# A change to a kernel

A Trainium2 kernel in raw Bass. Each change is traced through the code before it is run; then its result is given, and at the end why.

## The inputs

From the reference program:

~~~python
D_MODEL = 1024
BATCH = 1
SEQ = 256
DEPTH = 2
N_EVEN = (DEPTH + 1) // 2
N_ODD = DEPTH // 2
MLSTM_HEADS = 4
MLSTM_HEAD_DIM = 128
MLSTM_W = MLSTM_HEADS * MLSTM_HEAD_DIM
MLSTM_CHUNK = 128
CONV_K = 4
NSA_HEADS = 8
NSA_GROUPS = 2
NSA_HPG = NSA_HEADS // NSA_GROUPS
NSA_HEAD_DIM = 64
NSA_W = NSA_HEADS * NSA_HEAD_DIM
NSA_KV_W = NSA_GROUPS * NSA_HEAD_DIM
CMP_LEN = 32
CMP_STRIDE = 16
CMP_HIDDEN = 128
SEL_BLOCK = 64
SEL_TOPK = 16
WINDOW = 512
Q_BLOCK = 128
ROPE_THETA = 500000.0
ROPE_DIM = NSA_HEAD_DIM // 4
EVEN_MIX_W = MLSTM_W + NSA_W
MLSTM_SPLITS = (MLSTM_W,) * 5 + (MLSTM_HEADS, MLSTM_HEADS)
NSA_SPLITS = (NSA_W,) + (NSA_KV_W,) * 6 + (3 * NSA_HEADS, NSA_W)
MLSTM_COLS = sum(MLSTM_SPLITS)
NSA_COLS = sum(NSA_SPLITS)
EVEN_IN_COLS = MLSTM_COLS + NSA_COLS
HGRN_HEADS = 8
HGRN_HEAD_DIM = 128
HGRN_W = HGRN_HEADS * HGRN_HEAD_DIM
HGRN_CHUNK = 64
ODD_IN_COLS = 4 * HGRN_W
EPS = 1e-6
NEG = -1e30
DEPTH_2 = 1
N_META = 16
BLOCK = 128
HEAD_DIM = 64
D_FF = 2816
def setup_inputs(seed=0):
    out = dict(first_inputs(seed))
    for name, value in second_inputs(seed + 1).items():
        if name != "x":
            out[name + "_2"] = value
    return out
def setup_inputs(seed=0):
    import zlib
    import numpy as np
    out = dict(_drawn_inputs(seed))
    spreads = {}
    factors = {'mlstm_conv_b': 8.0,
     'mlstm_head_norm': 8.0,
     'nsa_q_norm': 8.0,
     'nsa_k_norm': 8.0,
     'cmp_k_pos': 8.0,
     'cmp_v_pos': 3.322,
     'hgrn_head_norm': 4.989,
     'ffn1_norm_2': 7.26,
     'mix_norm_2': 4.452,
     'rwkv_w_up_2': 4.806,
     'rwkv_k_k_2': 200.0,
     'rwkv_k_a_2': 3.846,
     'rwkv_lnx_w_2': 195.586,
     'rwkv_lnx_b_2': 194.794,
     'ffn2_norm_2': 27.916,
     'final_norm_2': 22.902}
    for name, (base, spread) in spreads.items():
        noise = np.random.default_rng([zlib.crc32(name.encode()), seed]).standard_normal(out[name].shape)
        drawn = base * np.exp(spread * noise) if base else spread * noise
        out[name] = __import__('jax').numpy.asarray(drawn.astype(out[name].dtype))
    for name, factor in factors.items():
        out[name] = (out[name] * factor).astype(out[name].dtype)
    return out
~~~

## The kernel

This version passes the check below. Parts that the changes do not touch are left out, as marked.

~~~python
from contextlib import ExitStack
import numpy as np
import concourse.bass as bass
from concourse import mybir
F32 = mybir.dt.float32
F32R = mybir.dt.float32r
BF16 = mybir.dt.bfloat16
U32 = mybir.dt.uint32
ALU = mybir.AluOpType
ACT = mybir.ActivationFunctionType
AX = mybir.AxisListType
P = 128
D = 1024
KT = D // P
T = 256
TM = 16
TT = T + TM
EPS = 1e-6
LNX_EPS = 64e-5
BIG = 1e30
NCMP = 15
FF = 2816
# ... lines 23 to 28 stand in the diff
RW_GROUPS = ((0, 8), (8, 8), (16, 1))
DECAY = float(np.exp(-0.5))
E_UNITS = 35
C_UNITS = 4
H_UNITS = 32
GU_UNITS = 2 * FT
DN_UNITS = FT
P_UNITS = 26
U_E = 0
C_AFTER = 11
U_C = U_E + C_AFTER
U_EO = U_E + E_UNITS + C_UNITS
U_H = U_EO + KT
U_HO = U_H + H_UNITS
U_F1 = U_HO + KT
U_P = U_F1 + GU_UNITS + DN_UNITS
U_PO = U_P + P_UNITS
U_F2 = U_PO + KT
N_UNITS = U_F2 + GU_UNITS + DN_UNITS
E_SMALL, E_KC, E_NQK, E_VSW, E_NZ, E_QK, E_V = 0, 1, 3, 9, 11, 15, 24
E_OZ = (23,) + tuple(range(28, 35))
E_PAIRS = (E_VSW, E_V, E_V + 2)
E_OWNER = "a" * 9 + "vv" + "a" * 4 + "v" * 8 + "a" + "vvvv" + "a" * 7
ATT_AT = {j: p for p, j in enumerate((17, 18, 19, 20, 21, 22, 23, 25, 27))}
CMP_AT = {18: 0, 20: 1}
ML_AT = {j: m for m, j in enumerate(range(28, 33))}
MIX_E = (4, 5, 6, 7, 0, 1, 2, 3)
H_F, H_Q, H_Z0, H_IV, H_Z1 = 0, 8, 16, 17, 25
H_OWNER = "a" * 17 + "v" * 8 + "a" * 7
P_RWKV = [12, 13, 4, 5, 6, 7, 0, 1, 2, 3] + [None] * 12 + [8, 9, 10, 11]
P_STICK = [None] * 10 + [(n, j) for j in range(4) for n in "qkv"] + [None] * 4
P_OWNER = "".join("a" if t is None else "v" for t in P_RWKV)
P_Z = {12: 0, 15: 1, 18: 2, 21: 3}
P_VT = {13: 0, 16: 1, 19: 2, 22: 3}
G_E = 0
G_EO = G_E + E_UNITS
G_H = G_EO + KT
G_HO = G_H + H_UNITS
G_F1 = G_HO + KT
G_P = G_F1 + GU_UNITS + KT
G_PO = G_P + P_UNITS
G_F2 = G_PO + KT
OWNER = (E_OWNER + "v" * KT + H_OWNER + "v" * KT + "v" * (GU_UNITS + KT) + P_OWNER
         + "v" * KT + "v" * (GU_UNITS + KT))
MM_BANKS = 4
def chunk_bank(c):
    return (2, 3, 6, 7)[c]
def drained(owner, g):
    return OWNER[:g + 1].count(owner)
def even_unit(j):
    return U_E + j + (C_UNITS if j >= C_AFTER else 0)
def _offsets(parts):
    at, out = 0, {}
    for name, n in parts:
        out[name] = at
        at += n
    return out, at
VEC, NVEC = _offsets([
    ("norm0", 8), ("norm1", 8), ("ffn1", 8), ("mix", 8), ("ffn2", 8), ("final", 8),
    ("ev_b", 35), ("conv_w", 32), ("conv_b", 8), ("mnorm", 4), ("nqk", 6), ("kcn", 1),
    ("fp_b", 8), ("qp_b", 8), ("z_b", 8), ("lb0", 8), ("lb1", 8), ("hnorm", 8),
    ("mu", 14), ("nmu", 14), ("w0", 4), ("a0", 4), ("k_k", 4), ("k_a", 4), ("r_k", 4), ("lnx_w", 4), ("lnx_b", 4),
    ("kpos", 16), ("vpos", 16)])
ROW, NROW = _offsets([("fbias", 4), ("vs", 128), ("vw", 128), ("v", 512), ("iv", 1024)])
MAT, NMAT = _offsets([("w2k", 64), ("w2v", 64), ("wup", 512), ("gup", 512)])
CST, NCST = _offsets([
    ("ident", 128), ("ones", 128), ("blk", 128), ("nge", 128),
    ("nones", 128), ("rwmask", 192), ("rwtail", 192), ("rlev", 6 * 64), ("rlevt", 64), ("istack", 64),
# ... lines 97 to 99 left out
def constants():
# ... lines 101 to 146 left out
    lev = [((row // (2 * b) == col // (2 * b)) & (row % (2 * b) < b) & (col % (2 * b) >= b)) for b in LEVELS]
    put("hlev", np.concatenate(lev, 1) * 1.0)
# ... lines 149 to 152 left out
    part = [m[np.arange(P) % 64][:, :64] for m in lev[:6]]
# ... lines 154 to 157 left out
def pack(i):
# ... lines 159 to 174 left out
    at = [0]
# ... lines 176 to 197 left out
    rows = np.concatenate([r(512)] + [512 + pair[j] for j in range(4)])
    units(f["ev_w_out"][0][rows])
# ... lines 200 to 292 left out
def program(nc, stream, vec_d, row_d, mat_d, cst_d, x_d, out_d):
    with ExitStack() as ctx:
# ... lines 295 to 297 left out
        def S(name):
            for engine, names in ONCE.items():
                if name in names:
                    name = engine + "_once"
            if name not in sems:
                sems[name] = ctx.enter_context(nc.semaphore(name))
            return sems[name]
# ... lines 305 to 326 left out
        ps = ctx.enter_context(nc.psum_tensor("ps", [P, 8, 512], F32))
# ... lines 328 to 375 left out
        hA = sb("hA", [P, 8, 2, P], at=hg)
# ... lines 377 to 436 left out
        def C(name, n=P, rows=P):
            at = CST[name]
            return cst[0:rows, at:at + n] if at < CST1 else cst1[0:rows, at - CST1:at - CST1 + n]
# ... lines 440 to 476 left out
        def _(pool):
# ... lines 478 to 491 left out
            def decays(lev):
                b = (LEVELS + (P,))[lev - 1]
                n = 8 * T // (2 * b)
                cv = fC.rearrange("p (n w) -> p n w", w=2 * b)
                d = dif[:, (lev - 1) % 2, :].rearrange("p (n w) -> p n w", w=2 * b)
                if lev >= 3:
                    pool.wait_ge(S("lev_qk"), 2 * lev - 2)
                if lev < 8:
# ... lines 500 to 525 left out
            for lev in range(3, 9):
                decays(lev)
# ... lines 528 to 531 left out
        def _(pe):
# ... lines 533 to 562 left out
            def token_pair(u, g, ready):
# ... lines 564 to 567 left out
                for tt in range(2):
                    for k in range(KT):
                        pe.wait_ge(S(ready[0]), ready[1] + k + 1)
                        tok, at = slice(TM + tt * P, TM + tt * P + P), slice(k * P, (k + 1) * P)
# ... lines 572 to 736 left out
                for g in range(2):
                    for i in range(4):
                        m = nc.tensor.transpose(ps[0:NCMP, 6 + g, i * P:(i + 1) * P], pc[:, qt * 8 + 4 * g + i, :], C("ident"))
                m.then_inc(S("cmp_t"), 1)
            def scores(p):
                qt, i = p // 4, p % 4
                nk = P * (qt + 1)
                if p == 0:
                    pe.wait_ge(S("rope_done"), 4)
                else:
                    pe.wait_ge(S("att_exp"), 4 * p)
                for kind in range(2):
                    o = kind * T
                    for g in range(2):
                        mm(ps[:, 4 + g, o:o + nk], nqk[64 * g:64 * g + 64, i, qt * P:(qt + 1) * P],
                           nqk[64 * g:64 * g + 64, 4 + kind, 0:nk], True, False)
                    for g in range(2):
                        m = mm(ps[:, 4 + g, o + nk - P:o + nk], ident_bf[:], later_bf[:], False, True)
                m.then_inc(S("att_s"), 1)
            def blocks(p, turn):
                if p < 4:
                    return [(kind, 0, g) for kind in range(2) for g in range(2)]
                return [(turn, st, g) for st in range(2) for g in range(2)]
            def turned(p, turn):
                t = p if p < 4 else 4 + 2 * (p - 4) + turn
                pe.wait_ge(S("att_p"), p + 1)
                if t:
                    pe.wait_ge(S("att_pt"), t)
                if t <= 2:
                    pe.wait_ge(S("cmp_tc"), t // 2 + 1)
                for n, (kind, st, g) in enumerate(blocks(p, turn)):
                    m = mm(ps[:, 6, n * P:(n + 1) * P], prob[:, p % 2, g, kind * T + st * P:kind * T + (st + 1) * P],
                           diag[:, p % 2, (2 * g + kind) * P:(2 * g + kind + 1) * P])
                m.then_inc(S("att_tr"), 1)
            def outputs(p):
                qt, i = p // 4, p % 4
                if p:
                    pe.wait_ge(S("att_o"), p)
                pe.wait_ge(S("cmp_tc"), qt + 1)
                for g in range(2):
                    at = (qt * 8 + 4 * g + i) * P
                    mm(ps[64 * g:64 * g + 64, 7, 0:P], vct[:, 64 * g:64 * g + 64], pcT[:, at:at + P], True, False)
                for turn in range(qt + 1):
                    t = p if p < 4 else 4 + 2 * (p - 4) + turn
                    pe.wait_ge(S("att_pt"), t + 1)
                    for n, (kind, st, g) in enumerate(blocks(p, turn)):
                        m = mm(ps[64 * g:64 * g + 64, 7, 0:P], vsw[:, kind, st, 64 * g:64 * g + 64], pt[:, t % 2, n * P:(n + 1) * P],
                               False, turn == qt and n >= 2)
                m.then_inc(S("att_av"), 1)
            def project(u0, g0, nth, t0, order=tuple(range(KT))):
                feature_pair(u0, g0, t0, ("mix_split", nth * KT), order)
                for m in range(2, KT):
                    feature_tile(u0 + m, g0 + m, t0, ("mix_split", nth * KT), order)
            def hgrn_in():
                ready = ("norm_h", KT)
                feature_pair(U_H, G_H, TM, ready)
                for j in range(2, H_UNITS):
                    if H_OWNER[j] == "a":
                        feature_tile(U_H + j, G_H + j, TM, ready)
                    elif (j - H_IV) % 2 == 0:
                        token_pair(U_H + j, G_H + j, ready)
            def hgrn():
                for lev in range(9):
                    q = qkl[:, lev % 2, :].rearrange("p (h t w) -> p h t w", h=8, t=2)
                    pe.wait_ge(S("lev_qk"), 2 * lev + 2)
                    if lev < 8:
                        b0 = 4 * ((lev + 1) % 2)
                        if lev == 1:
# ... lines 805 to 811 stand in the diff
                            query = q[:, h, tt, :] if lev else fQ[:, h, tt * P:(tt + 1) * P]
                            m = mm(ps[:, b0 + j // 4, (j % 4) * P:(j % 4 + 1) * P], key, query)
# ... lines 814 to 825 stand in the diff
                    mm(o[:, 0:P], v0, hA[:, h, 0, :])
                    mm(o[:, P:T], v0, hX[:, h, :], True, False)
                    m = mm(o[:, P:T], v1, hA[:, h, 1, :], False, True)
                    if h == 3:
                        m.then_inc(S("hg_o"), 1)
                m.then_inc(S("hg_o2"), 1)
                for j in range(4):
                    if j % 2 == 0:
                        pe.wait_ge(*once(("hg_sq", "hg_sq2")[j // 2]))
                    m = mm(ps[:, j, :], C("ones"), dif[:, 0, j * 512:(j + 1) * 512])
                    if j == 1:
                        m.then_inc(S("hg_ss"), 1)
                m.then_inc(S("hg_ss2"), 1)
            def ffn(tag, u0, g0, first):
                d0 = drained("v", g0 - 1)
                def gate_up(it, f4):
                    for j in range(2 * f4, 2 * f4 + 2):
                        pe.wait_ge(S("w_split"), it * 8 + (u0 + j + 1))
                        pe.wait_ge(S("drained_v"), it * 8 + (d0 + j - 3))
                        s = (u0 + j) % SLOTS
                        for k in range(KT):
                            at = slice(k * P, (k + 1) * P)
                            m = mm3(ps[:, (g0 + j) % MM_BANKS, 0:TT], whi[:, s, at], wlo[:, s, at], aH[:, k, :], aL[:, k, :],
                                    k == 0, k == KT - 1)
                        m.then_inc(S("w_used"), 1)
                feature_pair(u0, g0, 0, ("norm_h", NORMS.index(tag) * KT))
                for f4 in range(1, 4):
                    gate_up(0, f4)
                with pe.Fori(1, FT // 4) as it:
                    for f4 in range(4):
                        gate_up(it, f4)
                for f4 in range(FT % 4):
                    gate_up(FT // 4, f4)
                for m in range(KT):
                    b = bank(g0 + GU_UNITS + m)
                    for k in range(FT):
                        n = m * FT + k
                        u = u0 + GU_UNITS + n // KT
                        if n % KT == 0:
                            wh, wl = weights(u)
                        if m == 0:
                            pe.wait_ge(S("ffn_split"), first + k + 1)
                        last = mm3(ps[:, b, 0:TT], wh[:, n % KT, :], wl[:, n % KT, :], fH[:, k, :], fL[:, k, :],
                                   k == 0, k == FT - 1)
                        if n % KT == KT - 1:
                            last.then_inc(S("w_used"), 1)
            def mixer_in():
                between = {3: decay_rates, 5: learning_rates, 8: key_lengths}
                feature_pair(U_P, G_P, 0, ("norm_h", 3 * KT))
                for j in range(2, P_UNITS):
                    feature_tile(U_P + j, G_P + j, 0, ("norm_h", 3 * KT))
                    if j in between:
                        between[j]()
                    if j in P_Z:
                        stick_logits(P_Z[j])
                    if j - 3 in P_Z:
                        stick_outputs(P_Z[j - 3])
                    if j in P_VT:
                        stick_values(P_VT[j], G_P + j - 1)
                    if j - 2 in P_Z:
                        stick_sums(P_Z[j - 2])
            def decay_rates():
                pe.wait_ge(*once("lora_th"))
                for j in range(4):
                    m = mm(ps[:, 4 + j, 0:TT], mat[0:32, MAT["wup"] + j * P:MAT["wup"] + (j + 1) * P], pr[0:32, 12, 1:1 + TT])
                m.then_inc(S("lora_w"), 1)
            def learning_rates():
                pe.wait_ge(*once("decay_th"))
# ... lines 894 to 902 left out
            def stick_logits(m):
# ... lines 904 to 909 left out
                for lo, hi, k in ((0, 272, 0), (272, 416, 1), (416, 432, 2)):
                    for e in range(2):
                        rows = slice(64 * e, 64 * e + 64)
                        mm(ps[:, 4 + e, lo:hi], sbk[rows, m, k * P:(k + 1) * P], sbq[rows, m, k * P:TT], k == 0, False)
# ... lines 914 to 945 left out
            def rwkv():
                pe.wait_ge(S("bk_ready"), 2)
                pe.wait_ge(S("sb_out"), 4)
                halves = [slice(64 * i, 64 * i + 64) for i in range(2)]
# ... lines 950 to 980 left out
                def turned(b, src):
                    for j in whole:
                        m = nc.tensor.transpose(ps[:, b, j * P:(j + 1) * P], src(j), C("ident"))
# ... lines 984 to 1053 left out
                for c in range(4):
# ... lines 1055 to 1059 left out
                    for j in whole:
                        for a in range(2):
                            hh, h = slice((2 * j + a) * 64, (2 * j + a) * 64 + 64), 8 * p + 2 * j + a
# ... lines 1063 to 1151 left out
        def _(act):
            step, act_n = in_order(act, "act_step")
            def func(out, in_, f, sem="act_step", **kw):
                step(nc.scalar.activation(out, in_, f, **kw), sem)
# ... lines 1156 to 1160 left out
            def norm(tag, n):
# ... lines 1162 to 1164 left out
                if tag != "final":
                    for k in range(KT):
                        act.wait_ge(S("norm_x"), NORMS.index(tag) * KT + k + 1)
                        func(aH[:, k, TT - n:TT], hT[:, k, TT - n:TT], ACT.Copy, "norm_hi")
            def mix_high(ready, seen, tiles, c0):
                for i, k in enumerate(tiles):
                    act.wait_ge(S(ready), seen + i + 1)
                    func(aH[:, k, c0:TT], mixT[:, k, c0:TT], ACT.Copy, "mix_hi")
# ... lines 1173 to 1201 left out
            def high(v, it=0):
                act.wait_ge(S(f"w_ready{v % SLOTS}"), it * (8 // SLOTS * 16) + 16 * (v // SLOTS + 1))
                nc.scalar.activation(whi[:, v % SLOTS, :], ring[:, v % SLOTS, :], ACT.Copy).then_inc(S("w_high"), 1)
# ... lines 1205 to 1210 left out
            def drain(g, out, width=T, bias=None, rows=P):
                act.wait_ge(S("w_used"), used_by(g))
                kw = {"bias": bias} if bias is not None else {}
                func(out, ps[0:rows, g % MM_BANKS, 0:width], ACT.Identity, "drained_a", **kw)
            def even_in():
# ... lines 1216 to 1224 left out
                for j in range(E_UNITS):
# ... lines 1226 to 1235 left out
                    if j in CMP_AT:
                        qt = CMP_AT[j]
                        act.wait_ge(S("cmp_t"), qt + 1)
                        func(pcT[:, qt * 8 * P:(qt + 1) * 8 * P].rearrange("p (g n) -> p g n", g=2), ps[0:NCMP, 6:8, :], ACT.Copy, "cmp_tc")
# ... lines 1240 to 1247 left out
                for n, k in enumerate(MIX_E):
# ... lines 1249 to 1253 left out
                    func(aH[:, k, TM:TT], mixT[:, k, TM:TT], ACT.Copy, "mix_hi")
# ... lines 1255 to 1273 left out
            def by_feature():
                act.wait_ge(*once("hx_t"))
                func(hf[:, :, 0:2 * NCMP], ps[:, 6, 320:384].rearrange("p (k n) -> p k n", k=2)[:, :, 0:2 * NCMP], ACT.Copy, "hx_f")
            def second_layer():
                act.wait_ge(*once("w2_done"))
                func(vct[:], ps[0:NCMP, 6, 128:256], ACT.Copy)
                func(kct[:, 0, :], ps[:, 6, 64:64 + NCMP], ACT.Copy)
# ... lines 1281 to 1286 left out
                act.wait_ge(S("fgate"), 2)
                func(gl[:, 1, :], gl[:, 0, :], ACT.Abs)
                func(gl[:, 1, :], gl[:, 1, :], ACT.Exp, scale=-1.0)
                func(gl[:, 2, :], gl[:, 1, :], ACT.Ln, "log1p", bias=eps[:, 2:3])
            def gates():
                func(small[:, :, 8:32], small[:, :, 8:32], ACT.Tanh, "gates_th", scale=0.5)
                func(th[:, 0:4, :], nz[:], ACT.Tanh, "nz_th", scale=0.5)
                nc.scalar.preload_act_table_set(LOG_EXP)
            def mlstm(m):
                if m >= 1:
                    act.wait_ge(S("mlstm_o"), m)
                    if m >= 3:
                        act.wait_ge(S("mlstm_h"), m - 2)
                    func(mad[:, (m - 1) % 2, :], ps[:, 7, T:2 * T], ACT.Abs, "mlstm_d")
                if m < 4:
                    act.wait_ge(S("mlstm_s"), m + 1)
                    if m >= 2:
                        act.wait_ge(S("mlstm_st"), m - 1)
                    func(mem[:, m, :], ps[:, 4, 0:T], ACT.Exp, scale=-1.0)
                    func(mE[:, m % 2, 0:T], ps[:, 5, 0:T], ACT.Exp, scale=-1.0, bias=gl[:, 5, m:m + 1])
                    func(mE[:, m % 2, T:T + P], ps[:, 5, T:T + P], ACT.Exp, "mlstm_e", scale=-1.0,
                         bias=gl[:, 5, 4 + m:5 + m])
                else:
                    act.wait_ge(S("mlstm_h"), 4)
                    func(rs[:, 0:4, :], hm[:], ACT.Square, "mh_sq")
            def heads():
                act.wait_ge(*once("mh_ss"))
                r = rs[:, 0:4, :].rearrange("p a b -> p (a b)").rearrange("p (a b) -> p a b", b=512)
                func(r, ps[:, 4:6, :], ACT.Ln, scale=1.0 / P, bias=eps[:, 0:1])
                func(rs[:, 0:4, :], rs[:, 0:4, :], ACT.Exp, "mh_rs", scale=-0.5)
            def attend(p):
                if p >= 1:
                    for turn in range(1 if p <= 4 else 2):
                        t = p - 1 if p <= 4 else 4 + 2 * (p - 5) + turn
                        act.wait_ge(S("att_tr"), t + 1)
                        if t >= 2:
                            act.wait_ge(S("att_av"), t - 1 if t < 6 else 4 + (t - 4) // 2)
                        func(pt[:, t % 2, :], ps[:, 6, :], ACT.Copy, "att_pt")
                if p < 8:
                    nk = P * (p // 4 + 1)
                    act.wait_ge(S("att_max"), p + 1)
                    for g in range(2):
                        for kind in range(2):
                            func(prob[:, p % 2, g, kind * T:kind * T + nk], ps[:, 4 + g, kind * T:kind * T + nk], ACT.Exp, "att_exp",
                                 bias=pst[:, p % 2, 0, 2 * g + kind:2 * g + kind + 1],
                                 accum_out=pst[:, p % 2, 1, 2 * g + kind:2 * g + kind + 1])
            def hgrn_in():
                act.wait_ge(*once("lb_arg"))
                func(lbs[:, 0, :], lbs[:, 0, :], ACT.Tanh, "lb_th", scale=0.5)
                for j in range(H_UNITS):
                    if H_OWNER[j] == "a":
                        dst, bias, m = ((fF, "fp_b", j), (fQ, "qp_b", j - H_Q), (fZ, "z_b", j - H_Z0 - (8 if j > H_Z0 else 0)))[min(j // 8, 2)]
                        drain(G_H + j, dst[:, m, :], bias=V(bias, m))
                    ahead(U_H + j)
                    if H_OWNER[j] == "a":
                        if j == 7:
                            func(dif[:, 1, :].rearrange("p (a b) -> p a b", a=8), fF[:], ACT.Tanh, "f_th", scale=0.5)
                            act.wait_ge(S("f_ready"), 8)
                            func(fF[:], fF[:], ACT.Ln, "f_log")
                        if j == 15:
                            act.wait_ge(*once("f_read"))
                            func(dif[:, 1, :].rearrange("p (a b) -> p a b", a=8), fQ[:], ACT.Tanh, "q_th", scale=0.5)
                        if j == H_UNITS - 2:
                            powers((0,))
            def powers(levels):
                for lev in levels:
                    b = (LEVELS + (P,))[lev]
                    act.wait_ge(S("lev_d"), lev + (1 if lev < 7 else 2))
# ... lines 1355 to 1362 stand in the diff
                for i in range(2):
                    act.wait_ge(*once(("hg_o", "hg_o2")[i]))
                    func(dif[:, 0, i * 1024:(i + 1) * 1024], ps[:, 4 + 2 * i:6 + 2 * i, :].rearrange("p a b -> p (a b)"), ACT.Square,
                         ("hg_sq", "hg_sq2")[i])
                for i in range(2):
                    act.wait_ge(*once(("hg_ss", "hg_ss2")[i]))
                    r = dif[:, 1, i * 1024:(i + 1) * 1024]
                    func(r, ps[:, 2 * i:2 * i + 2, :].rearrange("p a b -> p (a b)"), ACT.Ln, scale=1.0 / P, bias=eps[:, 0:1])
                    func(r, r, ACT.Exp, ("hg_rs", "hg_rs2")[i], scale=-0.5)
                mix_high("mix_x", KT, range(KT), TM)
            def ffn(u0, g0, first):
                d0 = drained("v", g0 - 1)
                def gate(it, f4):
                    act.wait_ge(S("w_used"), it * 8 + (u0 + 2 * f4 + 1))
                    act.wait_ge(S("drained_v"), it * 8 + (d0 + 2 * f4 + 1 - 8))
                    nc.scalar.activation(fth[:, f4, :], ps[:, (g0 + 2 * f4) % MM_BANKS, 0:TT], ACT.Tanh,
                                         scale=0.5).then_inc(S("ffn_th"), 1)
                    ahead(u0 + 2 * f4, it)
                    ahead(u0 + 2 * f4 + 1, it)
                with act.Fori(0, FT // 4) as it:
                    for f4 in range(4):
                        gate(it, f4)
                for f4 in range(FT % 4):
                    gate(FT // 4, f4)
                act.wait_ge(S("ffn_th"), first + FT)
            def mixer_in():
                def lora():
                    act.wait_ge(S("drained_v"), drained("v", G_P + 1))
                    func(pr[0:32, 12, 1:1 + TT], pr[0:32, 12, 1:1 + TT], ACT.Tanh, "lora_th")
                    func(pr[:, 13, 1:1 + TT], pr[:, 13, 1:1 + TT], ACT.Tanh, "g_th", scale=0.5)
                def decay_rates():
                    act.wait_ge(*once("lora_w"))
                    for j in range(4):
                        func(pD[:, j, :], ps[:, 4 + j, 0:TT], ACT.Tanh, "decay_th" if j == 3 else "act_step", scale=0.5, bias=V("w0", j))
                def learning_rates():
                    act.wait_ge(*once("lora_a"))
                    for j in range(4):
                        func(pA[:, j, :], ps[:, 4 + j, 0:TT], ACT.Tanh, "a_th" if j == 3 else "act_step", scale=0.5, bias=V("a0", j))
                def key_squares():
                    nc.scalar.preload_act_table_set(LOG_EXP)
                    act.wait_ge(*once("kk_raw"))
                    func(pT[:], pK[:], ACT.Square, "kk_sq")
                def key_lengths():
                    act.wait_ge(*once("kk_n2"))
                    func(pT[:], pT[:], ACT.Ln, scale=2.0 ** 20)
                    func(pT[:], pT[:], ACT.Exp, "kk_rs", scale=-0.5, bias=eps[:, 3:4])
                def decay_products():
                    act.wait_ge(*once("cum"))
                    func(pT[:], pC[:], ACT.Exp, "e_c")
                def decay_quotients():
                    act.wait_ge(*once("cum_x"))
                    func(pD[:], pD[:], ACT.Exp, "e_cx")
                def decay_inverses():
                    func(pC[:], pC[:], ACT.Exp, "e_nc", scale=-1.0)
                between = {2: lora, 3: decay_rates, 5: learning_rates, 7: key_squares, 9: key_lengths,
                           14: decay_products, 15: decay_quotients, 17: decay_inverses}
                stick = {"q": sbq, "k": sbk, "v": sbv}
                n_shift = 0
                for j in range(P_UNITS):
                    act.wait_ge(S("w_used"), used_by(G_P + j))
                    now = ps[:, (G_P + j) % MM_BANKS, 0:TT]
                    if P_RWKV[j] is None:
                        kind, m = P_STICK[j]
                        func(stick[kind][:, m, 0:TT], now, ACT.Copy, "drained_a", scale=0.125 if kind == "q" else 1.0)
                    else:
                        if n_shift == 0:
                            act.wait_ge(S("sb_pad"), 3)
                        if n_shift >= 4:
# ... lines 1431 to 1440 left out
                    if j in P_VT:
                        m = P_VT[j]
                        act.wait_ge(S("sb_vt"), m + 1)
                        func(sbvt[:, :, m * P:(m + 1) * P], ps[:, 6, 0:3 * P].rearrange("p (t n) -> p t n", t=3), ACT.Copy, "sb_v")
# ... lines 1445 to 1451 left out
                    if j - 3 in P_Z:
                        m = P_Z[j - 3]
                        act.wait_ge(S("sb_av"), m + 1)
                        func(mixT[:, m, :], ps[:, 7, 0:TT], ACT.Copy, "sb_out")
                    if j in between:
                        between[j]()
            def rwkv():
                pair = lambda p: slice(8 * p, 8 * p + 8)
                by_head = lambda b: ps[:, b, :].rearrange("p (h j) -> p h j", j=64)
                for p in range(2):
                    act.wait_ge(S("r_ab"), 2)
                    func(rN0[:, pair(p), :], ps[:, 6:8, p * 256:(p + 1) * 256].rearrange("p a (j t) -> p a j t", j=4), ACT.Copy, "r_n0")
                for i, (out, b) in enumerate(((rWA[:, pair(0), 64:128], 3), (tokv[:, pair(0), :], 5),
                                              (rWA[:, pair(1), 64:128], 4), (tokv[:, pair(1), :], 6))):
                    act.wait_ge(S("r_tok"), i + 1)
                    func(out, by_head(b), ACT.Copy, "r_tokc")
                act.wait_ge(S("r_tok"), 5)
                func(rWA[:, 16, 64:128], ps[:, 7, 0:64], ACT.Copy)
                func(tokv[:, 16, :], ps[:, 7, 64:128], ACT.Copy, "r_tokc")
                for g, b in ((0, 3), (1, 4)):
                    act.wait_ge(S("r_w"), g + 1)
                    func(rWA[:, pair(g), 0:64], by_head(b), ACT.Copy, "r_wc")
                act.wait_ge(S("r_w"), 3)
                func(rWA[:, 16, 0:64], ps[:, 5, 0:64], ACT.Copy, "r_wc")
                for li, b in enumerate(RW_LEVELS):
                    for g in groups_at(b):
                        q0, n = RW_GROUPS[g]
                        act.wait_ge(S("r_x"), level_count(li, g))
                        func(rX[:, q0:q0 + n, :], ps[:, (0, 1, 7)[g], 0:64 * n].rearrange("p (q t) -> p q t", q=n), ACT.Copy, "r_xc")
                for g, b in ((0, 0), (1, 4)):
                    act.wait_ge(S("r_u"), g + 1)
                    func(rUM[:, pair(g), :].rearrange("p (b h) t -> p b h t", b=2),
                         ps[:, b:b + 2, :].rearrange("p b (h t) -> p b h t", h=4), ACT.Copy, "r_uc")
                act.wait_ge(S("r_u"), 3)
                func(rUM[:, 16, :], ps[:, 7, 0:P], ACT.Copy, "r_uc")
                for p in range(2):
                    act.wait_ge(S("r_r"), p + 1)
                    for e in range(2):
                        at = 128 * p + 64 * e
                        func(yT[:, :, at:at + 64], ps[:, 4 * p + e, 256:512].rearrange("p (j t) -> p j t", j=4), ACT.Copy,
                             "r_y0c" if e else "act_step")
                act.wait_ge(S("r_r"), 3)
                func(yT[:, :, 256:TT], ps[:, 0, 64:128].rearrange("p (j t) -> p j t", j=4), ACT.Copy, "r_y0c")
# ... lines 1495 to 1515 left out
        def _(dve):
# ... lines 1517 to 1569 left out
            def drain_pair(g, outs, off):
                dve.wait_ge(S("w_used"), used_by(g + 1))
                for j, out in enumerate(outs):
                    src = ps[:, (g + 1) % MM_BANKS, :].rearrange("p (t u n) -> p t u n", t=2, u=2)[:, :, j, :]
                    tt(out, src, mid(row[:, off + j * P:off + (j + 1) * P], 2), ALU.add, "drained_v")
# ... lines 1575 to 1717 left out
                if p >= 1:
                    qo, io = (p - 1) // 4, (p - 1) % 4
                    dve.wait_ge(S("att_av"), p)
                    stt(mixT[:, 4 + io, TM + qo * P:TM + (qo + 1) * P], ps[:, 7, 0:P], 0.5, nz[:, io, qo * P:(qo + 1) * P],
                        ALU.mult, ALU.mult, "att_o")
                if p < 8:
                    dve.wait_ge(S("att_exp"), 4 * p + 4)
                    r = pst[:, p % 2, 1, :]
                    step(nc.vector.reciprocal(r, r))
                    r2 = r.rearrange("p (g k) -> p g k", g=2)
                    tt(r2, r2, gate3()[:, qt, i:8:4, 1:3], ALU.mult)
                    tt(diag[:, p % 2, :].rearrange("p (n q) -> p n q", n=4), mid(C("ident"), 4), end(r, P), ALU.mult, "att_p")
            def residual(tag, g0, c0, scale=1.0):
                for m in range(KT):
                    if m >= 2:
                        add_square(tag, m - 1, TT - (TM if tag == "norm1" else 0))
                    dve.wait_ge(S("w_used"), used_by(g0 + m))
                    stt(xT[:, m, c0:TT], ps[:, (g0 + m) % MM_BANKS, 0:TT - c0], scale, xT[:, m, c0:TT], ALU.mult, ALU.add, "drained_v")
            def hgrn_in():
                lb = lambda j: lbs[:, j, :]
                l0, l1 = vec[:, VEC["lb0"]:VEC["lb0"] + 8], vec[:, VEC["lb1"]:VEC["lb1"] + 8]
                tt(lb(0), l0, l1, ALU.subtract, "lb_arg")
                dve.wait_ge(*once("lb_th"))
                ts(lb(1), lb(0), -0.25, 0.25, ALU.mult, ALU.add)
                ts(lb(2), lb(1), -1.0, 1.0, ALU.mult, ALU.add)
                ts(lb(3), lb(1), 0.5, None, ALU.mult)
                ts(lb(4), lb(1), -0.5, None, ALU.mult)
                step(nc.vector.memset(dif[:, 0, :], 1.0))
                step(nc.vector.memset(dif[:, 0, :].rearrange("p (n w) -> p n w", w=P)[:, :, 0:1], 0.0))
                dve.wait_ge(*once("f_th"))
                t8 = dif[:, 1, :].rearrange("p (a b) -> p a b", a=8)
                for h in range(8):
                    ts(fF[:, h, :], t8[:, h, :], lbs[:, 1, h:h + 1], lbs[:, 2, h:h + 1], ALU.mult, ALU.add, "f_ready")
                for h in range(8):
                    ts(fK[:, h, :], t8[:, h, :], lbs[:, 4, h:h + 1], lbs[:, 3, h:h + 1], ALU.mult, ALU.add,
                       "f_read" if h == 7 else "dve_step")
                dve.wait_ge(*once("f_log"))
                step(nc.vector.tensor_tensor_scan(fC, dif[:, 0, :], fF[:].rearrange("p a b -> p (a b)"),
                                                  0.0, ALU.mult, ALU.add))
                dve.wait_ge(*once("q_th"))
                stt(fQ[:], t8, 1.0, fQ[:], ALU.add, ALU.mult, "q_ready")
                dve.sem_inc(S("lev_qk"), 2)
                dve_n["lev_qk"] = 2
                for j in range(0, 8, 2):
                    drain_pair(G_H + H_IV + j, [ivt[:, :, (j + i) * P:(j + i + 1) * P] for i in range(2)], ROW["iv"] + j * P)
            def hgrn():
                def banks_of(lev):
                    for j in range(4):
                        dve.wait_ge(S("lev_s"), 4 * lev + j + 1)
                        out = hA[:, 2 * j:2 * j + 2].rearrange("p h t w -> p (h t w)")
                        src = ps[:, 4 * ((lev + 1) % 2) + j, :]
                        if lev == 0:
                            v = lambda ap: ap.rearrange("p (n w) -> p n w", n=4)
                            tt(v(out), v(src), mid(C("ident"), 4), ALU.mult, "lev_a")
                        else:
                            b = LEVELS[lev - 1]
                            v = lambda ap, n: ap.rearrange("p (n m w) -> p n m w", n=n, w=2 * b)[:, :, :, b:]
                            m = v(C("hlev", 7 * P)[:, (lev - 1) * P:lev * P], 1).broadcast_to([P, 4, P // (2 * b), b])
                            step(nc.vector.copy_predicated(v(out, 4), m.bitcast(U32), v(src, 4)), "lev_a")
                def products(lev):
                    b = (LEVELS + (P,))[lev - 1]
                    view = lambda ap: ap.rearrange("p (n w) -> p n w", w=2 * b)
                    d, o = view(dif[:, (lev - 1) % 2, :]), view(qkl[:, lev % 2, :])
                    flat = lambda t: view(t[:].rearrange("p a b -> p (a b)"))
                    dve.wait_ge(S("lev_e"), 2 * lev)
                    if lev >= 3:
                        dve.wait_ge(S("lev_s"), 4 * (lev - 1))
                    tt(o[:, :, 0:b], d[:, :, 0:b], flat(fK)[:, :, 0:b], ALU.mult, "lev_qk")
# ... lines 1786 to 1792 stand in the diff
                dve.wait_ge(*once("z_th"))
                stt(fZ, qkl[:, 1, :].rearrange("p (a b) -> p a b", a=8), 1.0, fZ, ALU.add, ALU.mult)
                for h in range(KT + 1):
                    at = slice(h * T, (h + 1) * T)
                    if h in (0, 4):
                        dve.wait_ge(*once(("hg_rs", "hg_rs2")[h // 4]))
                        half = slice(h * T, (h + 4) * T)
                        tt(dif[:, 1, half], dif[:, 1, half], ps[:, 4 + h // 2:6 + h // 2, :].rearrange("p a b -> p (a b)"), ALU.mult)
                    if h < KT:
                        stt(mixT[:, h, TM:TT], dif[:, 1, at], V("hnorm", h), fZ[:, h, :], ALU.mult, ALU.mult, "mix_x")
                    if h >= 1:
                        mix_low(KT + h, h - 1, TM)
            def ffn(u0, g0, first):
                d0 = drained("v", g0 - 1)
                def pair(it, f4, f):
                    half, prod = fhalf[:], fact[:, f4 % 2, :]
                    dve.wait_ge(S("ffn_th"), it * 4 + (first + f4 + 1))
                    dve.wait_ge(S("drained_v"), it * 8 + (d0 + 2 * f4))
                    nc.vector.scalar_tensor_tensor(out=half, in0=fth[:, f4, :], scalar=1.0,
                                                   in1=ps[:, (g0 + 2 * f4) % MM_BANKS, 0:TT], op0=ALU.add,
                                                   op1=ALU.mult).then_inc(S("drained_v"), 1)
                    dve.wait_ge(S("drained_v"), it * 8 + (d0 + 2 * f4 + 1))
                    dve.wait_ge(S("w_used"), it * 8 + (u0 + 2 * f4 + 2))
                    nc.vector.tensor_tensor(prod, half, ps[:, (g0 + 2 * f4 + 1) % MM_BANKS, 0:TT],
                                            ALU.mult).then_inc(S("drained_v"), 1)
                    dve.wait_ge(S("drained_v"), it * 8 + (d0 + 2 * f4 + 2))
                    nc.vector.tensor_copy(fH[:, f, :], prod).then_inc(S("ffn_hi"), 1)
                    dve.wait_ge(S("ffn_hi"), it * 4 + (first + f4 + 1))
                    nc.vector.tensor_tensor(fL[:, f, :], prod, fH[:, f, :].bitcast(F32),
                                            ALU.subtract).then_inc(S("ffn_split"), 1)
                    dve.wait_ge(S("ffn_split"), it * 4 + (first + f4 + 1))
                with dve.Fori(0, FT // 4) as it:
                    for f4 in range(4):
                        pair(it, f4, it * 4 + f4)
                for f4 in range(FT % 4):
                    pair(FT // 4, f4, FT - FT % 4 + f4)
                dve.wait_ge(S("drained_v"), d0 + GU_UNITS)
                dve_n["drained_v"] += GU_UNITS
                residual("mix" if first == 0 else "final", g0 + GU_UNITS, 0, 0.25)
            def mixer_in():
                k = pr[:, 4:8, 1:1 + TT]
                flat = lambda t: t[:].rearrange("p a b -> p (a b)")
                def raw_keys():
                    for j in range(4):
                        ts(pK[:, j, :], k[:, j, :], V("k_k", j), None, ALU.mult, sem="kk_raw" if j == 3 else "dve_step")
                def decay_rates():
                    dve.wait_ge(*once("decay_th"))
                    ts(pD[:], pD[:], -0.5 * DECAY, -0.5 * DECAY, ALU.mult, ALU.add)
                def learning_rates():
                    dve.wait_ge(*once("a_th"))
                    ts(pA[:], pA[:], 0.5, 0.5, ALU.mult, ALU.add)
                def key_lengths():
                    dve.wait_ge(*once("kk_ss"))
                    ts(pT[:], ps[:, 4:8, 0:TT], 1e-24, None, ALU.max, sem="kk_n2")
                def keys():
                    dve.wait_ge(*once("kk_rs"))
                    tt(pK[:], pK[:], pT[:], ALU.mult)
                    for j in range(4):
                        ts(pT[:, j, :], pA[:, j, :], 1.0, V("k_a", j), ALU.subtract, ALU.mult)
                def scaled_keys():
                    stt(k, pT[:], 1.0, k, ALU.add, ALU.mult)
                    tt(pA[:], pA[:], pK[:], ALU.mult)
                def cumulative():
                    step(nc.vector.memset(pT[:], 1.0))
                    step(nc.vector.memset(pT[:, :, 0:TT:RW_CHUNK], 0.0))
                    step(nc.vector.tensor_tensor_scan(flat(pC), flat(pT), flat(pD), 0.0, ALU.mult, ALU.add), "cum")
                def exclusive():
                    tt(pD[:], pC[:], pD[:], ALU.subtract, "cum_x")
# ... lines 1861 to 1897 left out
            def rwkv():
# ... lines 1899 to 1916 left out
                for i, (q0, b) in enumerate(((0, 0), (4, 2), (8, 4), (12, 0))):
                    dve.wait_ge(S("r_mats"), i + 2)
                    src = ps[:, b:b + 2, :].rearrange("p b (j w) -> p (b j) w", w=256)
                    step(nc.vector.copy_predicated(rGI[:, 0, q0:q0 + 4, :], mid(first, 4), src[:, :, 0:64]))
                    tt(rA[:, q0:q0 + 4, :], src[:, :, 64:256], mid(C("rwmask", 192), 4), ALU.mult, "r_mask")
# ... lines 1922 to 1925 left out
                for li, b in enumerate(RW_LEVELS):
                    for g in groups_at(b):
# ... lines 1928 to 1930 left out
                        src = ps[:, 7, 64:64 + 64 * k].rearrange("p (i q t) -> p i q t", i=k, q=1) if g == 2 else \
                            ps[:, 2 + 2 * g:2 + 2 * g + k, :].rearrange("p i (q t) -> p i q t", t=64)
                        tt(rGI[:, 0:k, q0:q0 + n, :], rGI[:, 0:k, q0:q0 + n, :], src, ALU.add, "r_g")
# ... lines 1934 to 2009 left out
~~~

## The check

Each version is built for the chip and then run in the instruction-level simulator with its race detector on. The run must end, and the outputs must be finite and agree with the reference within bounds. A version can fail by a data race, a semaphore race, a deadlock, NaN or inf, wrong values, a read of memory that it has not written, or a refusal by the build. The simulator fills memory that was never written with NaN and refuses most reads of bytes that still belong to an earlier tile.

## Change 1, to the kernel above

~~~diff
--- before.py
+++ after.py
@@ -23,6 +23,7 @@
 FT = FF // P
 SLOTS = 4
 LEVELS = (1, 2, 4, 8, 16, 32, 64)
+WIDE = 5
 RW_CHUNK = 64
 RW_CHUNKS = [(c, min(RW_CHUNK, TT - c)) for c in range(0, TT, RW_CHUNK)]
 RW_LEVELS = LEVELS[1:6]
@@ -805,7 +806,9 @@
                             pe.wait_ge(S("drained_a"), drained("a", G_HO - 1))
                             pe.wait_ge(S("drained_v"), drained("v", G_HO - 1))
                         if lev >= 2:
-                            pe.wait_ge(S("lev_a"), 4 * (lev - 1))
+                            pe.wait_ge(S("lev_a"), 4 * min(lev - 1, WIDE))
+                        if lev >= WIDE + 2:
+                            pe.wait_ge(S("lev_wide"), lev - 1 - WIDE)
                         for j in range(16):
                             h, tt = j // 2, j % 2
                             key = q[:, h, tt, :] if lev else fK[:, h, tt * P:(tt + 1) * P]
@@ -814,12 +817,13 @@
                             if j % 4 == 3:
                                 m.then_inc(S("lev_s"), 1)
                     else:
-                        pe.wait_ge(S("lev_a"), 4 * 7)
+                        pe.wait_ge(S("lev_wide"), 7 - WIDE)
                         for h in range(8):
                             m = mm(ps[:, 4 + h // 4, (h % 4) * P:(h % 4 + 1) * P], q[:, h, 0, :], q[:, h, 1, :])
                             if h % 4 == 3:
                                 m.then_inc(S("lev_s"), 1)
-                pe.wait_ge(S("lev_a"), 4 * 8 + 2)
+                pe.wait_ge(S("lev_a"), 4 * WIDE + 2)
+                pe.wait_ge(S("lev_wide"), 8 - WIDE)
                 for h in range(8):
                     o = ps[:, 4 + h // 2, (h % 2) * T:(h % 2 + 1) * T]
                     v0, v1 = [ivt[:, tt, h * P:(h + 1) * P] for tt in range(2)]
@@ -1355,8 +1359,22 @@
                     d = dif[:, lev % 2, :].rearrange("p (n w) -> p n w", w=2 * b)
                     func(d[:, :, 0:b], d[:, :, 0:b], ACT.Exp, "lev_e", scale=-1.0)
                     func(d[:, :, b:], d[:, :, b:], ACT.Exp, "lev_e")
+            def wide_blocks(lev):
+                b = LEVELS[lev - 1]
+                act.wait_ge(S("lev_a"), 4 * WIDE)
+                act.wait_ge(S("lev_s"), 4 * lev + 4)
+                b0 = 4 * ((lev + 1) % 2)
+                for at in range(0, P, 2 * b):
+                    rows, cols = slice(at, at + b), slice(at + b, at + 2 * b)
+                    src = ps[rows, b0:b0 + 4, :].rearrange("p a (i w) -> p (a i) w", w=P)[:, :, cols]
+                    out = hA[rows].rearrange("p h t w -> p (h t) w")[:, :, cols]
+                    func(out, src, ACT.Copy, "act_step" if at + 2 * b < P else "lev_wide")
             def hgrn():
-                powers(range(1, 8))
+                powers(range(1, 7))
+                wide_blocks(5)
+                powers((7,))
+                wide_blocks(6)
+                wide_blocks(7)
                 act.wait_ge(S("lev_s"), 4 * 8)
                 func(qkl[:, 1, :].rearrange("p (a b) -> p a b", a=8), fZ, ACT.Tanh, "z_th", scale=0.5)
                 nc.scalar.preload_act_table_set(LOG_EXP)
@@ -1786,7 +1804,8 @@
                     tt(o[:, :, b:], d[:, :, b:], flat(fQ)[:, :, b:], ALU.mult, "lev_qk")
                 for lev in range(1, 9):
                     products(lev)
-                    banks_of(lev - 1)
+                    if lev - 1 < WIDE:
+                        banks_of(lev - 1)
                 for j in range(2):
                     dve.wait_ge(S("lev_s"), 4 * 8 + j + 1)
                     step(nc.vector.tensor_copy(hX[:, 4 * j:4 * j + 4, :], ps[:, 4 + j, :].rearrange("p (h w) -> p h w", h=4)), "lev_a")
~~~

### Trace

1. The diff, hunk by hunk.
 - `WIDE = 5` is a new constant.
 - PE, levels 0 to 7: the wait `lev_a >= 4*(lev-1)` is capped at 20, and a `lev_wide` wait is added from level 7.
 - PE, level 8: the wait `lev_a >= 28` becomes `lev_wide >= 2`. Before the output matmuls, `lev_a >= 34` becomes `lev_a >= 22` and `lev_wide >= 3`.
 - ACT: new `wide_blocks(lev)` copies PSUM blocks into `hA`, and is called for levels 5, 6, 7 around `powers((7,))`.
 - DVE: `banks_of(lev - 1)` runs only for indices 0 to 4.

2. Are all levels still covered once? The DVE loop runs `lev` 1 to 8, so `banks_of` formerly covered 0 to 7. It now covers 0, 1, 2, 3, 4, and ACT covers 5, 6, 7. Level 8 still goes to `hX` by the two `tensor_copy` instructions. Nothing is missing or doubled.

3. Do the copied blocks equal the old mask? `constants` gives `(row // 2b == col // 2b) & (row % 2b < b) & (col % 2b >= b)`, and `banks_of(lev)` takes mask `lev-1`, `b = LEVELS[lev-1]`.
 - Level 5: b = 16. `at` is 0, 32, 64, 96, rows at..at+15, columns at+16..at+31.
 - Level 6: b = 32. `at` is 0, 64, rows 0-31 and 64-95, columns 32-63 and 96-127.
 - Level 7: b = 64. `at` is 0, rows 0-63, columns 64-127.
 Each is exactly the true area of its mask, so a plain copy writes the same elements as the predicated one.

4. Does the tile index agree? PE writes tile `j`, with h = j//2 and tt = j%2, at bank `b0 + j // 4`, columns `(j % 4) * P`. The source view `"p a (i w) -> p (a i) w"` gives index 4a+i = j. The destination `"p h t w -> p (h t) w"` gives 2h+t = j. Sixteen tiles appear on both sides, with shapes [16,16,16], [32,16,32] and [64,16,64]. The `b0` expression is the same as PE's: level 5 banks 0-3, level 6 banks 4-7, level 7 banks 0-3.

5. Is the operand legal for ScalarE? It may read and write PSUM and SBUF. Start partitions are 0, 32, 64, 96, and source and destination share them. The (a i) merge has one step, 128 elements, because banks are contiguous within a partition of `ps`. Partitions come from dim 0 only. Elsewhere `func` already reads several banks at once, as in `ps[:, 4:6, :]`. `hA` is given no dtype in its `sb` call; the helper is left out, but the DVE also copies into it from the F32 PSUM by `copy_predicated`. The Trainium skill page on ScalarE lists copy among the fillers of every table set, so the copy between Exps needs no special table.

6. PE bank reuse: level L overwrites the banks of level L-2.
 - Level 2 waits `lev_a >= 4`: `banks_of(0)` is done.
 - Level 5 waits 16: `banks_of(3)` has released banks 0-3.
 - Level 6 waits min(5,5)*4 = 20: `banks_of(4)` has released 4-7.
 - Level 7 waits 20 and `lev_wide >= 1`: `wide_blocks(5)` has released 0-3.
 - Level 8 writes banks 4, 5 and waits `lev_wide >= 2`: `wide_blocks(6)` has released 4-7.
 No bank is overwritten early.

7. Does `lev_wide` cover every block of its level? Only the last block increments it; earlier ones increment `act_step`. For level 5, at = 96 gives 128 < 128 false, hence `lev_wide`; for level 6, at = 64 does; for level 7, at = 0 does. Three increments result, matching 8 - 5 = 3. `func` sends all through `step` of `in_order`, whose body is left out. The PSUM page states ScalarE queues are strict FIFO, which by itself orders the queue, while the name and the `"decay_th" if j == 3 else "act_step"` usage show the helper serialising mixed semaphores. The last increment therefore stands for all.

8. Do ACT reads follow their matmuls? PE adds four `lev_s` per level 0 to 7. Level 5 ends at 24, level 6 at 28, level 7 at 32, and `4 * lev + 4` gives 24, 28, 32. The level-8 increments can only make later values 33 and 34. PE alone increments it, with matmuls completing in program order, so a meeting of the wait is unambiguous.

9. Can `hA` writes race? `banks_of(0)` writes all of `hA`, including zeros off the diagonal, and a late one would erase wide blocks. `act.wait_ge(S("lev_a"), 4 * WIDE)` asks for 20, which is five levels of four increments, all by DVE. Only the two `hX` copies follow, giving 21 and 22, and they write `hX`. The wide blocks are therefore after every DVE write of `hA`. PE reads `hA` after `lev_a >= 22` and `lev_wide >= 3`, so both writers are covered.

10. Does the new ACT order close a cycle?
 - `powers(6)` needs `lev_d >= 7`. The pool's decays(7) needs `lev_qk >= 12`, which is 2 + 2*5, so products(5). That needs `lev_e >= 10` from `powers(4)` and `lev_s >= 16` from PE level 3. All are earlier.
 - `wide_blocks(5)` needs `lev_a` 20, which is `banks_of(4)` right after products(5) and PE level 4. It also needs PE level 5, which waits `lev_qk >= 12` and `lev_a >= 16`.
 - `powers(7)` needs `lev_d >= 9`, so decays(8), which waits `lev_qk >= 14`, products(6). That needs `lev_e` 12 from `powers(5)` and `lev_s` 20. None needs the wide copies.
 - `wide_blocks(6)` needs PE level 6: `lev_qk` 14, `lev_a` 20.
 - `wide_blocks(7)` needs PE level 7: `lev_qk` 16, meaning products(7) with `lev_e` 14 from `powers(6)` and `lev_s` 24; and `lev_wide` 1, already given.
 - PE level 8 needs `lev_qk` 18, products(8): `lev_e` 16 from `powers(7)`, `lev_s` 28.
 The chain always moves forward.

11. Removing three `banks_of` calls also removes DVE waits on `lev_s`. Did products rely on them? products(lev) rewrites `qkl[lev % 2]`, read by PE level lev-2, and has its own `lev_s >= 4*(lev-1)`: for 6, 20 is PE level 4; for 8, 28 is PE level 6. The `dif` half it reads is guarded by `lev_e`. The pool's rewriting of `dif` goes by `lev_qk`, unchanged.

12. PSUM collisions between engines: with ACT on 0-3 for level 5, PE may be on 4-7. With ACT on 4-7 for level 6, PE level 7 is on 0-3, and level 8 is held. With ACT on 0-3 for level 7, PE level 8 and the DVE `hX` reads are on 4, 5. DVE reads of 4-7 by `banks_of(4)` ended before ACT began. The output matmuls into 4-7 wait `lev_a` 22, covering the `hX` reads, and `hg_ss` into 0-3 follows `hg_sq`, issued after the wide copies.

13. Downstream: `z_th` writes `qkl[:, 1]` after `lev_s >= 32`, when PE level 7 is through with it; level 8 uses half 0. Its DVE writer products(7) precedes PE level 7. The Square into `dif[:, 0]` follows `hg_o`, which follows `lev_a` 22 and so all products.

14. Unseen: whether a left-out pool line waits on `lev_a`, and how many semaphores are allocated; `lev_wide` is one more, created on first use by `S`. The printed lines show no other `lev_a` waiter.

15. Weighing: no fault follows from the printed lines. The riskiest new access is ACT writing into `hA`, which the DVE fills wholly at level 0, and `act.wait_ge(S("lev_a"), 4 * WIDE)` closes it. The PSUM reuse is closed by `pe.wait_ge(S("lev_wide"), lev - 1 - WIDE)`. The forecast is that the version passes, with the remaining doubt on hidden helpers.

Verdict before the run: it passes the check (chance of passing: 88 in 100).

### Result

The version passed the check. It also gave the right result on a Trainium2 chip.

## Why change 1 passed

A near version failed with a data race:

~~~text
RaceCondition: Single-core race (core 0)
WRITE(hA) without proper synchronization with prior op WRITE(hA) which is DVE instruction #291, but this WRITE is only synchronized with DVE instructions through #290.
Prior Instruction I-10909 : DVE CopyPredicated wait:S[lev_s]>=17 out=[dt.float32@hA_set+8:[[2048, 128], [16, 32], [1, 8]]] in=[dt.uint32@cst1_set+2146:[[2650, 128], [0, 4], [16, 8], [1, 8]], dt.float32@ps_set+2056:[[4096, 128], [16, 32], [1, 8]]]  update:S[lev_a]++1
[cut]
~~~

From that version to this one:

~~~diff
--- before.py
+++ after.py
@@ -1362,5 +1362,5 @@
             def wide_blocks(lev):
                 b = LEVELS[lev - 1]
-                act.wait_ge(S("lev_a"), 4)
+                act.wait_ge(S("lev_a"), 4 * WIDE)
                 act.wait_ge(S("lev_s"), 4 * lev + 4)
                 b0 = 4 * ((lev + 1) % 2)
~~~

The weakest place is ACT's first write into `hA` while the DVE may still be merging level 4. `act.wait_ge(S("lev_a"), 4 * WIDE)` asks for 20, that is all four increments of each of `banks_of(0)` to `banks_of(4)`.

The near version asked for 4. Its other wait, `lev_s` at 24, does order much: PE level 5 needs `lev_a` 16 and `lev_qk` 12, so `banks_of(3)` and `products(5)` are done. `banks_of(4)` comes after `products(5)` on the DVE and PE level 5 does not wait for it.

The message fits. The prior `CopyPredicated` waits `lev_s` 17 = 4*4+1 and takes 8 columns out of every 16, so it is level 4, bank j = 0. It is #291, and the write is ordered only through #290, likely the last product of `products(5)`. The second write is not named; it is likely the first block of `wide_blocks(5)`, rows 0-15, columns 16-31, which meets the predicated pattern in columns 24-31.

The deciding rule comes from the message: both writes to `hA` need a semaphore order between engines. The masks select different elements there. Whether the near version would harm a chip is not run.

The trace in hindsight. Step 9 decided it: it quotes the wait and counts 20 as five levels of four. Its example, a late `banks_of(0)`, is not the live danger, since PE level 5's `lev_a` 16 behind `lev_s` 24 already covers levels 0 to 3; the wait is needed for `banks_of(4)`, which "after every DVE write of `hA`" includes. Step 15 repeats the level 0 example. Steps 7 and 14 rest on left-out lines: the body of `in_order`, possible unseen `lev_a` waiters, and the semaphore count. The simulator pass settles these for the check. The message confirms that `hA` is float32, which step 5 inferred.

To carry over. When part of a chain of writes to one buffer moves to another engine, check that the new writer's first wait counts the old engine's last remaining write, and work out which writes its other waits already order.
